# A change to a kernel

A Trainium2 kernel in raw Bass. Each change is traced through the code before it is run; then its result is given, and at the end why.

## The inputs

From the reference program:

~~~python
D_MODEL = 1024
BATCH = 1
SEQ = 1024
DEPTH = 1
DEC_BATCH = 8
DEC_SEQ = 1
PAST_LEN = 2048
PAGE_SIZE = 128
HEAD_DIM = 64
N_Q_HEADS = 8
N_KV_HEADS = 2
GQA_GROUP = N_Q_HEADS // N_KV_HEADS
ATTN_WIDTH = N_Q_HEADS * HEAD_DIM
KV_WIDTH = N_KV_HEADS * HEAD_DIM
WINDOW = 128
ROT_DIM = HEAD_DIM // 4
ROPE_THETA = 500000.0
N_REC_HEADS = 4
REC_DK = 128
REC_DV = 128
REC_WIDTH = N_REC_HEADS * REC_DK
REC_VWIDTH = N_REC_HEADS * REC_DV
REC_CHUNK = 64
MIX_WIDTH = ATTN_WIDTH + REC_VWIDTH
IN_SIZES = (ATTN_WIDTH, KV_WIDTH, KV_WIDTH, REC_WIDTH, REC_WIDTH, REC_VWIDTH, REC_VWIDTH)
IN_WIDTH = sum(IN_SIZES)
SPLIT_POINTS = tuple(int(s) for s in np.cumsum(IN_SIZES)[:-1])
D_FF = -(-8 * D_MODEL // (3 * 256)) * 256
EPS = 1e-6
kernel_name = 'hymba_swa_sink_hgrn2_decode_step'
F32 = jnp.float32
_drawn_inputs = setup_inputs
def setup_inputs(seed: int = 0) -> dict:
    key = jax.random.key(seed)
    ks = jax.random.split(key, 20)
    w_keep = min(WINDOW, PAST_LEN)
    nrm = jax.random.normal
    return {
        'x_prompt': nrm(ks[0], (BATCH, SEQ, D_MODEL), F32),
        'x_sample': nrm(ks[1], (DEC_BATCH, DEC_SEQ, D_MODEL), F32),
        'cache_k_win': nrm(ks[2], (DEPTH, DEC_BATCH, w_keep, N_KV_HEADS, HEAD_DIM), F32),
        'cache_v_win': nrm(ks[3], (DEPTH, DEC_BATCH, w_keep, N_KV_HEADS, HEAD_DIM), F32),
        'state_hgrn': 0.5 * nrm(ks[4], (DEPTH, DEC_BATCH, N_REC_HEADS, REC_DK, REC_DV), F32),
        'w_in': nrm(ks[5], (DEPTH, D_MODEL, IN_WIDTH), F32) * D_MODEL ** -0.5,
        'w_out': nrm(ks[6], (DEPTH, MIX_WIDTH, D_MODEL), F32) * MIX_WIDTH ** -0.5,
        'w_gate': nrm(ks[7], (DEPTH, D_MODEL, D_FF), F32) * D_MODEL ** -0.5,
        'w_up': nrm(ks[8], (DEPTH, D_MODEL, D_FF), F32) * D_MODEL ** -0.5,
        'w_down': nrm(ks[9], (DEPTH, D_FF, D_MODEL), F32) * D_FF ** -0.5,
        'norm_pre_mix': 1.0 + 0.02 * nrm(ks[10], (DEPTH, D_MODEL), F32),
        'norm_post_mix': 1.0 + 0.02 * nrm(ks[11], (DEPTH, D_MODEL), F32),
        'norm_pre_ffn': 1.0 + 0.02 * nrm(ks[12], (DEPTH, D_MODEL), F32),
        'norm_post_ffn': 1.0 + 0.02 * nrm(ks[13], (DEPTH, D_MODEL), F32),
        'attn_sinks': nrm(ks[14], (DEPTH, N_Q_HEADS), F32),
        'rec_lb': 0.5 * nrm(ks[15], (DEPTH + 1, REC_WIDTH), F32),
        'rec_out_norm': 1.0 + 0.02 * nrm(ks[16], (DEPTH, N_REC_HEADS, REC_DV), F32),
    }
def setup_inputs(seed=0):
    import zlib
    import numpy as np
    out = dict(_drawn_inputs(seed))
    spreads = {}
    factors = {'norm_post_mix': 3.39,
     'norm_pre_ffn': 3.478,
     'norm_post_ffn': 4.751,
     'attn_sinks': 3.609,
     'rec_out_norm': 3.352}
    for name, (base, spread) in spreads.items():
        noise = np.random.default_rng([zlib.crc32(name.encode()), seed]).standard_normal(out[name].shape)
        drawn = base * np.exp(spread * noise) if base else spread * noise
        out[name] = __import__('jax').numpy.asarray(drawn.astype(out[name].dtype))
    for name, factor in factors.items():
        out[name] = (out[name] * factor).astype(out[name].dtype)
    return out
~~~

## The kernel

This version passes the check below. Parts that the changes do not touch are left out, as marked.

~~~python
import math
import numpy as np
import concourse.bass as bass
from concourse import mybir
F32 = mybir.dt.float32
F32R = mybir.dt.float32r
U8 = mybir.dt.uint8
ALU = mybir.AluOpType
ACT = mybir.ActivationFunctionType
AX = mybir.AxisListType
P = 128
DM = 1024
SEQ, DECB = 1024, 8
ROWS = SEQ + DECB
KT = DM // P
HD, NQ, NKV = 64, 8, 2
GRP = NQ // NKV
WIN = 128
NREC, RD = 4, 128
DFF = 2816
FT = DFF // P
CH = 3
CW = ROWS // CH
NBLK = SEQ // P
RT = NBLK + 1
LEVELS = 7
# ... lines 27 to 31 left out
NEG = -1.0e30
# ... lines 33 to 35 left out
TILES = [("k", 0), ("v", 0)] + [("q", t) for t in range(4)]
# ... lines 37 to 39 left out
NIN = len(TILES)
NOUT = DM // P
N12 = NIN + NOUT
LEAD = 4
ORDER = [(n, c) for c in range(CH) for n in range(LEAD)] + [(n, c) for n in range(LEAD, NIN) for c in range(CH)]
UNITS = NIN * CH
LAST_UNIT = [max(u for u, (m, _) in enumerate(ORDER) if m == n) for n in range(NIN)]
NORM_ROWS = {0: (0, 1, 2), 1: (3,), 2: (4,), 3: (5,), 4: (6,), 5: (7,), 6: (8,)}
TICKS = 2 * UNITS
AT0 = 16
# ... lines 50 to 61 stand in the diff
    return (P * i, P if i < NBLK else DECB)
def shape_constants():
    ident = np.eye(P, dtype=np.float32)
    perm = np.zeros((P, P), np.float32)
    half = ROT // 2
    for b in range(0, P, HD):
        for d in range(half):
            perm[b + d + half, b + d] = -1.0
# ... lines 70 to 73 left out
    amask = np.where(band, 0.0, NEG).astype(np.float32)
# ... lines 75 to 80 left out
    cos, sin = np.ones((P, ROWS), np.float32), np.zeros((P, ROWS), np.float32)
# ... lines 82 to 85 left out
def build(nc, t_in, t_out):
# ... lines 87 to 96 left out
    mix, o = at("mix", [P, KT, ROWS], F32, o)
# ... lines 98 to 100 left out
    ident, o = at("ident", [P, P], F32, o)
# ... lines 102 to 112 left out
    rnorm = small("rnorm", [P, NREC])
# ... lines 114 to 152 left out
    amask, o = at("amask", [P, 2 * WIN], F32, o)
# ... lines 154 to 163 left out
    cos, oo = at("cos", [P, ROWS], F32, at_krow)
    sin, oo = at("sin", [P, ROWS], F32, oo)
    perm, _ = at("perm", [P, P], F32, at_krow - 2 * 4096 - 4064)
    kwin, _ = at("kwin", [P, P], F32, at_krow - 2 * 4096)
    lmask32, _ = at("lmask32", [P, LEVELS, P], F32, at_krow - 4096)
# ... lines 169 to 173 left out
    xr0b, _ = at("xr0b", [P, DM], F32, at_prob)
    hr0b, _ = at("hr0b", [P, DM], F32, at_krow - 2 * 4096)
# ... lines 176 to 181 left out
    gb0, _ = at("gb0", [P, DM], F32, at_hq)
# ... lines 183 to 188 left out
    ib, _ = at("ib", [DECB, DECB, P], F32, region + 8256)
    orn = hk
# ... lines 191 to 201 left out
    xr, o = at("xr", [P, 2, DM], F32, o)
    tr, o = at("tr", [P, 2, DM], F32, o)
# ... lines 204 to 206 left out
    x2r, o = at("x2r", [P, 2, DM], F32, o)
    assert o <= end - 2 * 4096
    x2b, _ = at("x2b", [P, RT, DM], F32, base)
# ... lines 210 to 218 left out
    pair = [nc.alloc_psum_tensor(f"pair{i}", [P, 2, 512], F32) for i in range(4)]
    bank = [pair[i // 2][:, i % 2, :] for i in range(8)]
    J = [bank[0], bank[1]]
    BS, BP, BO, BR = bank[2], bank[3], bank[4], bank[5]
    BL = [bank[6], bank[7]]
    NB = [bank[2], bank[3], bank[6], bank[7]]
    sems = {}
    def sem(name):
        if name not in sems:
            sems[name] = nc.alloc_semaphore(name)
        return sems[name]
# ... lines 230 to 241 left out
    def cols(c):
        return slice(CW * c, CW * c + CW)
# ... lines 244 to 248 left out
    def weight_parts(n):
        dst = raw[:, n % 2]
# ... lines 251 to 274 left out
    def unit_index(kind, m, c):
        return ORDER.index((TILES.index((kind, m)), c))
    def split_at(tick):
        out = [n for n, t in ((4, 19), (5, 21), (NIN, 118), (NIN + 1, 121), (NIN + 2, 124), (NIN + 3, 126), (NIN + 4, 128),
                              (NIN + 5, 130)) if t == tick]
        if tick % 6 == 1 and 6 <= tick // 6 + 2 < NIN:
            out.append(tick // 6 + 2)
        return sorted(out)
# ... lines 283 to 296 stand in the diff
        if d % 2 == 0:
            for step, i in (("PT", d // 2 - 1), ("OT", d // 2 - 2), ("S", d // 2)):
                if 0 <= i < NITEM:
# ... lines 300 to 303 left out
    def recurrence_steps(tick):
        out = []
        for h in range(NREC):
            d = tick - (HG0 + HGS * h)
            if d in (-4, -1):
                out.append(("it" + "ab"[d == -1], h))
            if d == -1:
                out.append(("prep", h))
            if d == 0:
# ... lines 313 to 325 stand in the diff
        out = []
        if tick % 2 == 1 and (tick - 3) // 2 in ROPE_UNITS and tick >= 3:
            out.append(("rot", ROPE_UNITS.index((tick - 3) // 2)))
        out += [("vt", n) for n, t in enumerate((12, 22, 24)) if t == tick]
# ... lines 330 to 332 left out
    def sample_steps(tick):
# ... lines 334 to 336 left out
        for h in range(NREC):
            d = tick - (SR0 + SRS * h)
            out += [(s, h) for s, v in (("r_turn", 0), ("r_outer", 2), ("r_o", 4)) if d == v]
        d = tick - (SR0 + SRS * NREC)
        out += [(s,) for s, v in (("r_rows", 0), ("r_cols", 2)) if d == v]
        return out
    def y_added(i):
        by_vector = i in Y_VECTOR
# ... lines 345 to 350 stand in the diff
    @blk.sync
    def _(sp):
        def load_x(i):
            if i >= 3:
                sp.wait_ge(sem("h_rows"), i - 2)
            sp.dma_start(xr_first(i), x_rows(i)).then_inc(sem(f"x0_in{i % 3}"), 16)
        def load_weight(n):
            if n >= 2:
                sp.wait_ge(sem("w_split"), n - 1)
            for dst, src in weight_parts(n):
                sp.dma_start(dst, src).then_inc(sem(f"raw_in{n % 2}"), 16)
        load_x(0)
        sp.dma_start(gb0[:], gain("norm_pre_mix")).then_inc(sem("g_in"), 16)
        sp.dma_start(ident[:], t_in["c_ident"]).then_inc(sem("id_in"), 16)
# ... lines 365 to 375 stand in the diff
            sp.dma_start(lbl[:, l, :], t_in["rec_lb"][l].rearrange("(h p) -> p h", p=P), allow_slow_non_contiguous=True).then_inc(sem("const_in"), 16)
        sp.dma_start(rnorm[:], t_in["rec_out_norm"][0].rearrange("h v -> v h"), allow_slow_non_contiguous=True).then_inc(sem("const_in"), 16)
        for b in range(DECB):
            sp.dma_start(sinkc[NQ * b:NQ * b + NQ, :], t_in["attn_sinks"].rearrange("o h -> h o"), allow_slow_non_contiguous=True).then_inc(sem("const_in"), 16)
        for i in range(6, RT):
            load_x(i)
        stores = 0
        for tick in range(TICKS):
# ... lines 384 to 391 left out
            if tick == AT0 + 2 * NITEM + 5:
                sp.wait_ge(sem("at_out"), NITEM)
                sp.wait_ge(sem("kw_out"), 1)
                for dst, cache, new in ((ks, "cache_k_win", kn_s), (vs, "cache_v_win", vrow[:, NBLK, :])):
                    sp.dma_start(dst[0:P - 1, :, :], t_in[cache][0, :, 1:WIN].rearrange("b w n d -> w b (n d)"))\
                      .then_inc(sem("win_in"), 16)
                    for b in range(DECB):
                        sp.dma_start(dst[P - 1:P, b, :], new[b:b + 1, :]).then_inc(sem("win_in"), 16)
            if tick == SA0:
                sp.wait_ge(sem("win_in"), WIN_LOADS)
                for src, dst in ((ks, "k_s"), (vs, "v_s")):
                    sp.dma_start(t_out[dst][0].rearrange("b w n d -> w b (n d)"), src[:]).then_inc(sem("stored"), 16)
            for step in sample_steps(tick + 1):
                if step[0] == "r_turn":
# ... lines 406 to 411 left out
                    sp.dma_start(st[:], t_in["state_hgrn"][0, :, h].rearrange("b k v -> k b v")).then_inc(sem("st_in"), 16)
# ... lines 413 to 449 left out
        for i in range(RT):
# ... lines 451 to 458 left out
            sp.wait_ge(sem("x2"), i + 1)
            r, w = rows_of(i)
            sp.dma_start(x2d[r:r + w, :], x2r[0:w, i % 2, :]).then_inc(sem(f"x2_out{i % 2}"), 16)
# ... lines 462 to 473 left out
        sp.wait_ge(sem("up_mm"), 6 * GROUPS)
# ... lines 475 to 477 left out
        sp.dma_start(x2b[0:DECB, NBLK, :], x2d[SEQ:ROWS, :]).then_inc(sem("x2_back1"), 16)
        for i in range(RT):
            sp.wait_ge(*y_added(i))
            sp.dma_start(y_rows(i), x2b[0:rows_of(i)[1], i, :]).then_inc(sem("y_out"), 16)
        sp.wait_ge(sem("y_out"), 16 * RT)
    @blk.gpsimd
    def _(pool):
        def weight_lo(n, slot=None):
            hi, lo = w_tiles(n) if slot is None else (w_hi[:, slot], w_lo[:, slot])
            pool.wait_ge(sem("w_hi_done"), n + 1)
            pool.tensor_tensor(lo, raw[:, (n if slot is None else slot) % 2], hi.bitcast(F32), ALU.subtract)\
                .then_inc(sem("w_split"), 1)
# ... lines 490 to 493 left out
        pool.wait_ge(sem("const_in"), NCONST)
        pool.tensor_copy(lmask[:], lmask32[:]).then_inc(sem("lmask_done"), 1)
        for tick in range(TICKS):
            for step in recurrence_steps(tick):
                if step[0] == "prep":
# ... lines 499 to 502 left out
                    for n in range(1, LEVELS + 1):
                        src = r_f[:, 0:SEQ] if n == 1 else g_level(n - 1)
                        if n > 1:
                            pool.wait_ge(sem("g_prod"), LEVELS * h + n - 1)
                        v = src.rearrange("p (b e) -> p b e", e=2)
# ... lines 508 to 515 stand in the diff
                .then_inc(sem("h_lo_done"), 1)
        def down_lo_tile(g, j):
            pool.wait_ge(sem("d_hi_done"), 2 * g + j + 1)
            pool.tensor_tensor(d_lo[:, j, :], draw[:, j, :], d_hi[:, j, :].bitcast(F32), ALU.subtract)\
# ... lines 520 to 535 stand in the diff
            if slot in DOWN_SLOTS:
                down_lo_tile(0, DOWN_SLOTS.index(slot))
        def down_lo(g):
# ... lines 539 to 555 left out
        for i in range(RT):
            if i not in Y_VECTOR:
# ... lines 558 to 560 left out
                pool.tensor_tensor(x2b[0:w, i, :], ty[0:w, i % 4, :], x2b[0:w, i, :], ALU.add).then_inc(sem("y_pool"), 1)
    @blk.scalar
    def _(act):
        def copy(out, in_):
            return act.activation(out, in_, ACT.Copy)
        def weight_hi(n, slot=None, count=None, used=None):
            hi = w_tiles(n)[0] if slot is None else w_hi[:, slot]
            part = (n if slot is None else slot) % 2
            act.wait_ge(sem(f"raw_in{part}"), raw_count[n] if count is None else count)
            if used is not None:
                act.wait_ge(sem(used[0]), used[1])
            elif NIN + 2 <= n < NIN + 6:
                act.wait_ge(sem("o_mm"), NREC)
                act.wait_ge(sem("s_os"), NREC)
                act.wait_ge(sem("st_out"), 16 * NREC)
                act.wait_ge(sem("stp_out"), 16 * NREC)
            elif n >= N12:
                act.wait_ge(sem("unit"), UNITS + 2 * NOUT + (0, 1, 6, 7)[n - N12] + 1)
            elif n >= NIN + 6:
                act.wait_ge(sem("unit"), LAST_UNIT[n - 8] + 1)
            elif n >= 4:
                act.wait_ge(sem("unit"), LAST_UNIT[n - 4] + 1)
            copy(hi, raw[:, part]).then_inc(sem("w_hi_done"), 1)
# ... lines 584 to 586 left out
        def squares(i):
            r, w = rows_of(i)
            act.wait_ge(sem(f"x0_in{i % 3}"), 16 * (i // 3 + 1))
            if i >= 3:
                act.wait_ge(sem("n_tr"), 2 * (i - 2))
            act.activation(hr_first(i), xr_first(i), ACT.Square, accum_out=ss[0:w, 0, i:i + 1]).then_inc(sem("n_ss"), 1)
            root(std[0:w, 0, i:i + 1], ss[0:w, 0, i:i + 1], 1.0 / DM, "n_ss", i + 1).then_inc(sem("n_std"), 1)
        def high(i, tr_sem, hi_sem, banks):
            r, w = rows_of(i)
            for kk in range(2):
                q = 2 * i + kk
                act.wait_ge(sem(tr_sem), q + 1)
                copy(act_hi[:, 4 * kk:4 * kk + 4, r:r + w],
                     banks[q % len(banks)].rearrange("p (k r) -> p k r", k=4)[:, :, 0:w]).then_inc(sem(hi_sem), 1)
# ... lines 601 to 604 left out
        def unit_read(u):
            kind, m, c = unit_of(u)
            act.wait_ge(sem("unit"), u + 1)
            src = J[u % 2][:, 0:CW]
            if kind == "k":
                copy(kraw[:, cols(c)], src).then_inc(sem("unit_act"), 1)
            elif kind == "v":
                copy(vt[:, cols(c)], src).then_inc(sem("unit_act"), 1)
            elif kind == "q":
                copy(mix[:, m, cols(c)], src).then_inc(sem("unit_act"), 1)
            elif kind == "ri":
# ... lines 616 to 620 left out
                copy(r_i[:, cols(c)], src).then_inc(sem("unit_act"), 1)
            else:
# ... lines 623 to 625 left out
                act.activation(th[:, s % 2, :], src, ACT.Tanh, scale=0.5).then_inc(sem("unit_act"), 1)
        def mix_high(c):
            act.wait_ge(sem("at_out"), NITEM)
            act.wait_ge(sem("s_mixed"), 1)
            copy(act_hi[:, 0:4, cols(c)], mix[:, 0:4, cols(c)]).then_inc(sem("mix_hi"), 1)
            act.wait_ge(sem("th_read"), units_before(SILU, UNITS - CH + c + 1))
            if c == CH - 1:
                act.wait_ge(sem("mix_done"), 1)
# ... lines 634 to 642 stand in the diff
                act.wait_ge(sem("lb_in"), 1)
                act.activation(lbt[:, 2:4, :], lbt[:, 0:2, :], ACT.Exp).then_inc(sem("lb_exp"), 1)
            for n in split_at(tick):
                weight_hi(n)
            for step in rot_steps(tick):
                if step[0] == "vt":
                    act.wait_ge(sem("v_turned"), step[1] + 1)
                    b0, n = V_GROUPS[step[1]]
                    if n == 4:
                        copy(vrow[:, b0:b0 + 4, :], BR.rearrange("p (b d) -> p b d", b=4)).then_inc(sem("v_rows"), 1)
                    else:
                        copy(vrow[0:DECB, b0, :], BR[0:DECB, 0:P]).then_inc(sem("v_rows"), 1)
                if step[0] == "kw":
                    act.wait_ge(sem("kw_mm"), 1)
                    copy(kn_s[:, :], BR[0:DECB, P:2 * P])
                    copy(kwin[:], BR[:, 0:P]).then_inc(sem("kw_out"), 1)
            for step, i in attention_steps(tick):
# ... lines 660 to 677 left out
                elif step == "OT":
                    act.wait_ge(sem("at_ot"), i + 1)
                    copy(mix[:, t, P * j:P * j + P], BO[:, P:2 * P]).then_inc(sem("at_out"), 1)
            for step in recurrence_steps(tick):
                h = step[1]
                if step[0] in ("ita", "itb"):
# ... lines 684 to 687 left out
                    copy(irow[:, 4 * a:4 * a + 4, :], BR.rearrange("p (b d) -> p b d", b=4)).then_inc(sem("i_rows"), 1)
                if step[0] in ("kta", "ktb"):
                    a = step[0] == "ktb"
                    act.wait_ge(sem("k_turned"), 2 * h + a + 1)
                    copy(krow[:, 4 * a:4 * a + 4, :], BR.rearrange("p (b d) -> p b d", b=4)).then_inc(sem("k_rows"), 1)
# ... lines 693 to 723 left out
                    act.activation(px[0:n, :], BP[0:n, 0:P], ACT.Square, accum_out=sst[0:n, 5:6]).then_inc(sem("so_ss"), 1)
                    root(sst[0:n, 6:7], sst[0:n, 5:6], 1.0 / (4 * RD), "so_ss", 1).then_inc(sem("so_std"), 1)
            if tick % 2:
# ... lines 727 to 734 stand in the diff
                act.wait_ge(sem("hf_done"), q - 1)
            act.activation(sg[:, e, :], bank[e][:, 0:CW], ACT.Silu).then_inc(sem("gate_done"), 1)
        def hidden_hi(q, j, c, e):
            act.wait_ge(sem("hf_done"), q + 1)
            copy(h_hi[:, j, cols(c)], hf[:, e, :]).then_inc(sem("h_hi_done"), 1)
        for slot in range(SLOTS):
            for step, i in row_steps(slot):
# ... lines 742 to 749 left out
                if step == "mid":
                    act.wait_ge(sem("x2"), i + 1)
# ... lines 752 to 754 left out
                if step == "in":
                    high(i, "h2_tr", "h2_hi", bank[6:8])
            if slot < 24:
                m, c = slot % NOUT, slot // NOUT
                u = UNITS + slot
# ... lines 760 to 766 stand in the diff
                if slot % 2 == 0:
                    gate(q, q % 2, q < 2)
                else:
                    hidden_hi(q, q % 2, q // 2, q % 2)
            if slot in DOWN_SLOTS:
                j = DOWN_SLOTS.index(slot)
                act.wait_ge(sem("h2_rows"), RT)
# ... lines 774 to 809 left out
    def _(pe):
# ... lines 811 to 827 left out
        def take_br(sem_name, value):
            nonlocal br_free
            if br_free is not None:
                pe.wait_ge(sem(br_free[0]), br_free[1])
            br_free = (sem_name, value)
        bl_free = None
        def take_bl(sem_name, value):
            nonlocal bl_free
            if bl_free is not None:
                pe.wait_ge(sem(bl_free[0]), bl_free[1])
            bl_free = (sem_name, value)
        for tick in range(TICKS):
            u, half = tick // 2, tick % 2
            n, c = ORDER[u]
            if half == 0:
# ... lines 843 to 845 left out
                if u < LEAD * CH:
                    pe.wait_ge(sem("n_lo"), 2 * min(RT, chunk_of_rows(c)))
# ... lines 848 to 852 left out
            mm = products(J[u % 2][:, 0:CW], w_tiles(n), c, 4 * half, 4 * half + 4)
            if half:
                mm.then_inc(sem("unit"), 1)
            for step in rot_steps(tick):
# ... lines 857 to 863 stand in the diff
                    src = kraw[:, cols(c)] if kind == "k" else mix[:, m, cols(c)]
                    take_br("rot_read", r + 1)
                    pe.matmul(BR[:, 0:CW], perm[:], src, start=True, stop=True).then_inc(sem("rot_mm"), 1)
                if step[0] == "vt":
                    b0, nb = V_GROUPS[step[1]]
                    pe.wait_ge(sem("unit_act"), unit_index("v", 0, 1 if step[1] == 0 else 2) + 1)
                    take_br("v_rows", step[1] + 1)
# ... lines 871 to 874 left out
                if step[0] == "kw":
                    pe.wait_ge(sem("rope"), ROPE_UNITS.index(unit_index("k", 0, 2)) + 1)
# ... lines 877 to 881 left out
            for step, i in attention_steps(tick):
                t, j, e = i // NBLK, i % NBLK, i % 2
                kbs = (1,) if j == 0 else (0, 1)
                if step == "S":
                    c = (P * (j + 1) - 1) // CW
                    pe.wait_ge(sem("rope"), 1 + max(ROPE_UNITS.index(unit_index(*x, c)) for x in (("k", 0), ("q", t))))
                    if i == 0:
                        pe.wait_ge(sem("n_lo"), 2 * RT)
# ... lines 890 to 892 left out
                    if j == 0:
                        pe.matmul(out[:, :, WIN:], mix[:, t, 0:P], kt2[:, :, 0:P], start=True, stop=True).then_inc(sem("at_s"), 1)
# ... lines 895 to 918 left out
            for step in recurrence_steps(tick):
# ... lines 920 to 958 left out
                if step[0] == "u":
# ... lines 960 to 962 left out
                    for c in range(NBLK):
                        mm = pe.matmul(BL[c // 4][:, P * (c % 4):P * (c % 4) + P], krow[:, c, :], irow[:, c, :], start=True, stop=True)
                    mm.then_inc(sem("u_mm"), 1)
                if step[0] == "o":
                    take_bl("o_norm", h + 1)
                    for c in range(NBLK):
                        out = BL[c // 4][:, P * (c % 4):P * (c % 4) + P]
                        mm = pe.matmul(out, ast[:, c, :], irow[:, c, :], start=True, stop=(c == 0))
# ... lines 971 to 984 stand in the diff
                    pe.wait_ge(sem("at_out"), NITEM)
                    for a, b in ((0, BS), (1, BP)):
                        for c in range(4):
                            mm = pe.transpose(b[:, P * c:P * c + P], ks[:, 4 * a + c, :], ident[:])
# ... lines 989 to 995 left out
                if step[0] == "s_turn":
                    pe.wait_ge(sem("s_scored"), 1)
                    pe.transpose(BP[0:DECB * NQ, 0:P], stx[:], ident[:]).then_inc(sem("s_turn"), 1)
                if step[0] == "s_back":
                    pe.wait_ge(sem("s_prob"), 1)
                    pe.transpose(BP[:, 0:DECB * NQ], px[:], ident[0:DECB * NQ, 0:DECB * NQ]).then_inc(sem("s_back"), 1)
# ... lines 1002 to 1028 left out
                if step[0] == "r_rows":
                    pe.wait_ge(sem("s_os"), NREC)
                    pe.transpose(BP[0:NREC * DECB, 0:P], o_s[:].rearrange("p h b -> p (h b)"), ident[:]).then_inc(sem("so_turned"), 1)
                if step[0] == "r_cols":
                    n = NREC * DECB
                    pe.wait_ge(sem("so_norm"), 1)
                    pe.transpose(BP[:, 0:n], px[0:n, :], ident[0:n, 0:n]).then_inc(sem("so_cols"), 1)
# ... lines 1036 to 1040 left out
        for slot in range(SLOTS):
            for step, i in row_steps(slot):
                if step == "out":
                    pe.wait_ge(sem("unit_act"), UNITS + NOUT * min(CH, (P * i + rows_of(i)[1] - 1) // CW + 1))
                    if i:
                        pe.wait_ge(sem("p_t"), i)
                    cols_to_rows(i, pair[2], "p_tr")
                if step == "in":
                    pe.wait_ge(sem("h2_rows"), i + 1)
                    rows_to_cols(tr[0:rows_of(i)[1], i % 2, :], i, bank[6:8], "h2_tr", "h2_lo")
            if slot < 24:
# ... lines 1052 to 1060 left out
                products(J[u % 2][:, 0:CW], w_tiles(n), c, 0, KT).then_inc(sem("unit"), 1)
            else:
# ... lines 1063 to 1066 left out
                if c == 0:
                    pe.wait_ge(sem("w_split"), N12 + 2 * j + k + 1)
# ... lines 1069 to 1073 left out
                products(bank[2 * k + q % 2][:, 0:CW], (w_hi[:, s4], w_lo[:, s4]), c, 0, KT).then_inc(sem(("gate_mm", "up_mm")[k]), 1)
        def up(g):
            for j in range(2):
                for c in range(CH):
                    q = 6 * g + 3 * j + c
                    e = (3 * j + c) % 2
                    for k in range(2):
                        if c == 0:
                            pe.wait_ge(sem("w_split"), 4 * g + (N12 + 2 * j + k + 1))
                        pe.wait_ge(sem(("gate_done", "hf_done")[k]), q - 1)
                        s4 = (N12 + 2 * j + k) % 4
                        products(bank[2 * k + e][:, 0:CW], (w_hi[:, s4], w_lo[:, s4]), c, 0, KT)\
# ... lines 1086 to 1107 stand in the diff
        down(0, True, False)
        with pe.Fori(1, GROUPS - 1) as g:
            up(g)
            down(g, False, False)
        up(GROUPS - 1)
        down(GROUPS - 1, False, True)
        for i in range(len(LAST_ROWS), RT):
            last_rows(i)
    @blk.vector
    def _(dve):
# ... lines 1118 to 1123 left out
        def norm_rows(i):
# ... lines 1125 to 1129 left out
            dve.scalar_tensor_tensor(out=hr_first(i), in0=xr_first(i), scalar=rstd[0:w, 0, i:i + 1],
                                     in1=gb0[0:w, :], op0=ALU.mult, op1=ALU.mult).then_inc(sem("h_rows"), 1)
        def low(i, hi_sem, lo_sem, banks):
            r, w = rows_of(i)
            for kk in range(2):
                q = 2 * i + kk
                dve.wait_ge(sem(hi_sem), q + 1)
                dve.tensor_tensor(act_lo[:, 4 * kk:4 * kk + 4, r:r + w],
                                  banks[q % len(banks)].rearrange("p (k r) -> p k r", k=4)[:, :, 0:w],
                                  act_hi[:, 4 * kk:4 * kk + 4, r:r + w].bitcast(F32), ALU.subtract).then_inc(sem(lo_sem), 1)
# ... lines 1140 to 1145 stand in the diff
            then(dve.tensor_scalar(nsink[:], sink[:], -1.0, None, ALU.mult))
            dve.wait_ge(sem("lb_exp"), 1)
            then(dve.tensor_tensor(lbt[:, 5, :], lbt[:, 2, :], lbt[:, 3, :], ALU.add))
            then(dve.reciprocal(lbt[:, 6, :], lbt[:, 5, :]))
            then(dve.tensor_tensor(lbt[:, 4, :], lbt[:, 2, :], lbt[:, 6, :], ALU.mult))
            then(dve.tensor_scalar(lbt[:, 5, :], lbt[:, 4, :], -0.5, 0.5, ALU.mult, ALU.add))
            then(dve.tensor_tensor(lbt[:, 6, :], lbt[:, 4, :], lbt[:, 5, :], ALU.add))
        f_scale, f_shift = lbt[:, 5, :], lbt[:, 6, :]
# ... lines 1154 to 1160 stand in the diff
            then(dve.tensor_tensor(x, x, cos[:, cols(c)], ALU.mult))
            ins = dve.tensor_tensor(tmp, BR[:, 0:CW], sin[:, cols(c)], ALU.mult)
            ins.then_inc(sem("rot_read"), 1)
            dve.wait_ge(sem("rot_read"), r + 1)
            if kind == "q":
                dve.tensor_tensor(x, x, tmp, ALU.add).then_inc(sem("rope"), 1)
            else:
# ... lines 1168 to 1170 left out
                dve.tensor_tensor(kt2[HD:P, 1, cols(c)], kraw[HD:P, cols(c)], tmp[HD:P, :], ALU.add).then_inc(sem("rope"), 1)
        sm_rope = hk
        def unit_read(u):
            kind, m, c = unit_of(u)
            src = J[u % 2][:, 0:CW]
            if kind == "ri":
                if c == CH - 1:
                    dve.wait_ge(sem("unit_act"), u + 1)
                    dve.tensor_copy(i_s[:, m, :], r_i[:, SEQ:ROWS]).then_inc(sem("s_saved"), 1)
# ... lines 1180 to 1183 left out
            if kind == "rf":
                if m and c == 0:
                    dve.wait_ge(sem("g_prod"), LEVELS * (m - 1) + 1)
                dve.tensor_scalar(r_f[:, cols(c)], th[:, s % 2, :], f_scale[:, m:m + 1], f_shift[:, m:m + 1],
                                  ALU.mult, ALU.add).then_inc(sem("th_read"), 1)
                dve.wait_ge(sem("th_read"), s + 1)
                if c == CH - 1:
                    dve.tensor_copy(f_s[:, m, :], r_f[:, SEQ:ROWS]).then_inc(sem("f_done"), 1)
                    dve.tensor_scalar(k_s[:, m, :], r_f[:, SEQ:ROWS], -1.0, 1.0, ALU.mult, ALU.add).then_inc(sem("ks_saved"), 1)
            elif kind == "rq":
                if m and c == 0:
                    dve.wait_ge(sem("diag_mm"), m)
                dve.scalar_tensor_tensor(out=r_q[:, cols(c)], in0=th[:, s % 2, :], scalar=1.0, in1=src,
                                         op0=ALU.add, op1=ALU.mult).then_inc(sem("th_read"), 1)
# ... lines 1198 to 1200 left out
            else:
                w = CW if c < CH - 1 else CW - DECB
                dve.scalar_tensor_tensor(out=th[:, s % 2, :], in0=th[:, s % 2, :], scalar=1.0, in1=src,
                                         op0=ALU.add, op1=ALU.mult).then_inc(sem("g_gate"), 1)
                dve.wait_ge(sem("g_gate"), units_before(("rg",), u) + 1)
                dve.wait_ge(sem("o_cols"), 2 * (m + 1))
                dst = mix[:, 4 + m, CW * c:CW * c + w]
                if c == CH - 1:
                    then(dve.tensor_copy(g_s[:, m, :], th[:, s % 2, w:CW]))
                dve.tensor_tensor(dst, dst, th[:, s % 2, 0:w], ALU.mult).then_inc(sem("th_read"), 1)
        def decay(h, n):
# ... lines 1212 to 1219 left out
            dve.tensor_tensor(qv[:, :, 1, :], qv[:, :, 1, :], bc(gv[:, :, 0].unsqueeze(2), [P, nb, hs]), ALU.mult)
            dve.tensor_tensor(kv[:, :, 0, :], kv[:, :, 0, :], bc(gv[:, :, 1].unsqueeze(2), [P, nb, hs]), ALU.mult)\
                .then_inc(sem("hq_step"), 1)
        def mix_low(c):
            for kk in range(2):
                dve.wait_ge(sem("mix_hi"), 2 * c + kk + 1)
                dve.tensor_tensor(act_lo[:, 4 * kk:4 * kk + 4, cols(c)], mix[:, 4 * kk:4 * kk + 4, cols(c)],
# ... lines 1227 to 1235 stand in the diff
                if step[0] == "rot":
                    rope(step[1])
            for step, i in attention_steps(tick):
                t, j, e = i // NBLK, i % NBLK, i % 2
                k0 = WIN if j == 0 else 0
                if step == "S":
# ... lines 1242 to 1250 left out
                    dve.tensor_tensor(tsum[:, e, :], sink[:, t:t + GRP + 1:GRP], negm[:, e, :], ALU.add).then_inc(sem("at_max"), 1)
# ... lines 1252 to 1255 left out
                elif step == "PV":
# ... lines 1257 to 1259 left out
                    dve.tensor_tensor(orow[:], BO[:, 0:P].rearrange("p (g d) -> p g d", g=2),
                                      bc(rden[:, e, :].unsqueeze(2), [P, 2, HD]), ALU.mult).then_inc(sem("at_or"), 1)
            for step in recurrence_steps(tick):
                h = step[1]
                if step[0] == "prep":
                    dve.wait_ge(sem("f_done"), h + 1)
                    if h:
                        dve.wait_ge(sem("o_turned"), 2 * h)
                    dve.tensor_tensor(hq[:], r_q[:, 0:SEQ], r_f[:, 0:SEQ], ALU.mult)
                    dve.tensor_scalar(hk[:], r_f[:, 0:SEQ], -1.0, 1.0, ALU.mult, ALU.add).then_inc(sem("hq_prep"), 1)
# ... lines 1270 to 1280 left out
                if step[0] == "level":
# ... lines 1282 to 1289 left out
                    dve.copy_predicated(av[:, :, :, 1, :], bc(mv.unsqueeze(1), [P, NBLK, nb, hs]),
                                        BL[n % 2].rearrange("p (c b s) -> p c b s", c=NBLK, s=hs)).then_inc(sem("level_read"), 1)
# ... lines 1292 to 1307 left out
                if step[0] == "o":
                    dve.wait_ge(sem("o_std"), h + 1)
                    then(dve.reciprocal(orstd[:], ostd[:]))
                    then(dve.tensor_scalar(orstd[:], orstd[:], 0.25, None, ALU.mult))
                    for a in range(2):
                        ins = dve.tensor_tensor(orn[:, 4 * P * a:4 * P * a + 4 * P].rearrange("p (b t) -> p b t", b=4),
# ... lines 1314 to 1324 stand in the diff
                    dve.wait_ge(sem("qp_zero"), 1)
                    dve.wait_ge(sem("at_out"), NITEM)
                    for g in range(NKV):
                        ins = dve.tensor_copy(qp[HD * g:HD * g + HD, :, GRP * g:GRP * g + GRP].rearrange("p b t -> p t b"),
                                              mix[HD * g:HD * g + HD, 0:GRP, SEQ:ROWS])
                    ins.then_inc(sem("qp_done"), 1)
                if step[0] == "s_turn":
# ... lines 1332 to 1335 left out
                    dve.tensor_tensor(sst[0:n, 2:3], sinkc[:, 0:1], sst[0:n, 1:2], ALU.add).then_inc(sem("s_max"), 1)
# ... lines 1337 to 1339 left out
                    dve.tensor_scalar(px[:], px[:], sst[0:n, 4:5], None, ALU.mult).then_inc(sem("s_prob"), 1)
# ... lines 1341 to 1346 left out
                if step[0] == "r_turn":
# ... lines 1348 to 1353 left out
                    dve.tensor_tensor(ib[:], bc(ki[:, 1, :].unsqueeze(1), [DECB, DECB, P]),
                                      bc(ident[0:DECB, 0:DECB].unsqueeze(2), [DECB, DECB, P]), ALU.mult).then_inc(sem("s_ib"), 1)
                if step[0] == "r_outer":
                    h = step[1]
                    dve.wait_ge(sem("s_outer"), h + 1)
                    for a, b in ((0, BS), (1, BO)):
                        dve.tensor_tensor(st[:, 4 * a:4 * a + 4, :], st[:, 4 * a:4 * a + 4, :], b.rearrange("p (b d) -> p b d", b=4),
                                          ALU.add).then_inc(sem("s_state"), 1)
# ... lines 1362 to 1365 left out
                if step[0] == "r_rows":
# ... lines 1367 to 1369 left out
                    dve.tensor_scalar(px[0:n, :], BP[0:n, 0:P], sst[0:n, 7:8], 0.25, ALU.mult, ALU.mult).then_inc(sem("so_norm"), 1)
# ... lines 1371 to 1375 left out
            if tick % 2:
                unit_read(tick // 2)
                c = tick // 2 - (UNITS - CH)
                if c == CH - 1:
                    dve.tensor_tensor(mix[:, 4:8, SEQ:ROWS], o_s[:], g_s[:], ALU.mult).then_inc(sem("mix_done"), 1)
                if c >= 0:
                    mix_low(c)
        def hidden(q, e, first=False):
            dve.wait_ge(sem("up_mm"), q + 1)
            dve.wait_ge(sem("gate_done"), q + 1)
            if not first:
                dve.wait_ge(sem("h_lo_done"), q - 1)
            dve.tensor_tensor(hf[:, e, :], bank[2 + e][:, 0:CW], sg[:, e, :], ALU.mult).then_inc(sem("hf_done"), 1)
        for slot in range(SLOTS):
            for step, i in row_steps(slot):
                r, w = rows_of(i)
                if step == "out":
                    dve.wait_ge(sem("p_std"), i + 1)
                    then(dve.reciprocal(rstd[0:w, 0, i:i + 1], std[0:w, 0, i:i + 1]))
                    if i == 0:
                        dve.wait_ge(sem("g_in"), 48)
# ... lines 1397 to 1402 stand in the diff
                    dve.scalar_tensor_tensor(out=tr[0:w, i % 2, :], in0=x2r[0:w, i % 2, :], scalar=rstd[0:w, 1, i:i + 1],
                                             in1=gb2[0:w, :], op0=ALU.mult, op1=ALU.mult).then_inc(sem("h2_rows"), 1)
                if step == "in":
                    low(i, "h2_hi", "h2_lo", bank[6:8])
# ... lines 1407 to 1409 left out
        def last_rows(i):
            r, w = rows_of(i)
            dve.wait_ge(sem("y_std"), i + 1)
            then(dve.reciprocal(rstd[0:w, 1, i:i + 1], std[0:w, 1, i:i + 1]))
            if i == 0:
                dve.wait_ge(sem("g_in"), 64)
            dve.scalar_tensor_tensor(out=ty[0:w, i % 4, :].rearrange("p (a b) -> p a b", a=2), in0=pair[i % 2][0:w, :, :],
                                     scalar=rstd[0:w, 1, i:i + 1], in1=gbl[0:w, :].rearrange("p (a b) -> p a b", a=2),
                                     op0=ALU.mult, op1=ALU.mult).then_inc(sem("y_t"), 1)
            if i in Y_VECTOR:
                dve.wait_ge(sem("y_t"), i + 1)
                dve.wait_ge(*x2_back(i))
                dve.tensor_tensor(x2b[0:w, i, :], ty[0:w, i % 4, :], x2b[0:w, i, :], ALU.add).then_inc(sem("y_vector"), 1)
        def up(g):
            for j in range(2):
                for c in range(CH):
                    hidden(6 * g + (3 * j + c), (3 * j + c) % 2)
# ... lines 1427 to 1441 stand in the diff
        with dve.Fori(1, GROUPS - 1) as g:
            up(g)
            down(g)
        up(GROUPS - 1)
        down(GROUPS - 1, False, True)
        for i in range(len(LAST_ROWS), RT):
            last_rows(i)
# ... lines 1449 to 1452 left out
def kernel(**inputs):
# ... lines 1454 to 1458 left out
    t_in = {name: nc.dram_tensor(f"{name}_dram", a.shape, mybir.dt.from_np(a.dtype), kind="ExternalInput").ap()
# ... lines 1460 to 1464 left out
~~~

## The check

Each version is built for the chip and then run in the instruction-level simulator with its race detector on. The run must end, and the outputs must be finite and agree with the reference within bounds. A version can fail by a data race, a semaphore race, a deadlock, NaN or inf, wrong values, a read of memory that it has not written, or a refusal by the build. The simulator fills memory that was never written with NaN and refuses most reads of bytes that still belong to an earlier tile.

## Change 1, to the kernel above

~~~diff
--- before.py
+++ after.py
@@ -50,12 +50,15 @@
 NITEM = 4 * NBLK
 HG0, HGS = 55, 18
 SA0 = 88
-SR0, SRS = 98, 6
+SR0, SRS = 99, 6
 SLOTS = 24 + 12
 ROW_OUT = (9, 11, 17, 19, 21, 24, 25, 27, 29)
 ROW_IN = (12, 14, 20, 22, 24, 27, 28, 30, 32)
 DOWN_SLOTS = (33, 34)
-LAST_ROWS = [(1, 1), (1, 3), (2, 1), (2, 3), (2, 5)]
+CHUNKS = tuple((CW * c, CW) for c in range(CH))
+LAST_CHUNKS = ((0, CW), (CW, CW), (2 * CW, 7 * P - 2 * CW), (7 * P, ROWS - 7 * P))
+LAST_ROWS = [(1, 1), (1, 3), (2, 1), (2, 3), (2, 6), (3, 1), (3, 5)]
+X2_VECTOR = (5, 8)
 Y_VECTOR = (6, 8)
 GROUPS = FT // 2
 def rows_of(i):
@@ -283,14 +286,14 @@
     def row_steps(slot):
         return ([("in", i) for i in range(RT) if ROW_IN[i] == slot] + [("mid", i) for i in range(RT) if ROW_OUT[i] + 1 == slot]
                 + [("out", i) for i in range(RT) if ROW_OUT[i] == slot])
-    def first_tiles(slot):
-        return [N12 + k for k, v in enumerate((19, 20, 23, 24)) if v == slot]
+    def slot_tiles(slot):
+        return [NIN + 6 + k for k, v in enumerate((1, 3, 19, 20, 23, 24)) if v == slot]
     def chunk_of_rows(c):
         return -(-CW * (c + 1) // P)
     SILU = ("rq", "rg", "rf")
     ROPE = ("k", "q")
     WIN_LOADS = 2 * (1 + DECB) * 16
-    NCONST = 8 * 16 + DECB * 16 + 16
+    NCONST = 5 * 16 + DECB * 16 + 16
     def attention_steps(tick):
         d = tick - AT0
         out = []
@@ -313,13 +316,13 @@
                 out.append(("diag", h))
             if 1 <= d <= LEVELS:
                 out.append(("level", h, d - 1))
-            out += [(s, h) for s, v in (("kta", 9), ("ktb", 10), ("u", 11), ("o", 13), ("ota", 15), ("otb", 16)) if d == v]
+            out += [(s, h) for s, v in (("kta", 9), ("ktb", 10), ("u", 11), ("o", 13), ("ot", 16)) if d == v]
         return out
     def br_uses():
         out = []
         for tick in range(TICKS):
             out += rot_steps(tick)
-            out += [("br", s) for s in recurrence_steps(tick) if s[0] in ("ita", "itb", "kta", "ktb", "ota", "otb")]
+            out += [("br", s) for s in recurrence_steps(tick) if s[0] in ("ita", "itb", "kta", "ktb")]
         return out
     ROPE_UNITS = [u for u in range(UNITS) if unit_of(u)[0] in ROPE]
     def rot_steps(tick):
@@ -345,6 +348,14 @@
         return sem("y_vector" if by_vector else "y_pool"), sum((k in Y_VECTOR) == by_vector for k in range(i + 1))
     def x2_back(i):
         return (sem("x2_back0"), 16) if i < 4 else (sem("x2_back1"), 32)
+    def add_x(eng, i):
+        w = rows_of(i)[1]
+        eng.wait_ge(sem("p_t"), i + 1)
+        eng.wait_ge(sem(f"x_in{i % 2}"), 16 * (i // 2 + 1))
+        if i >= 2:
+            eng.wait_ge(sem(f"x2_out{i % 2}"), 16 * (i // 2))
+            eng.wait_ge(sem("h2_rows"), i - 1)
+        eng.tensor_tensor(x2r[0:w, i % 2, :], tr[0:w, i % 2, :], xr[0:w, i % 2, :], ALU.add).then_inc(sem("x2"), 1)
     V_GROUPS = [(0, 4), (4, 4), (8, 1)]
     block = nc.Block()
     blk = block.__enter__()
@@ -365,11 +376,15 @@
         load_x(1)
         load_x(2)
         load_weight(0)
-        for i in range(3, 6):
-            load_x(i)
-            load_weight(i - 2)
-        for dst, src in ((perm[:], t_in["c_perm"]), (amask[:], t_in["c_amask"]), (lmask32[:], t_in["c_lmask"]),
-                         (cos[:], t_in["c_cos"]), (sin[:], t_in["c_sin"]),
+        load_x(3)
+        load_weight(1)
+        load_x(4)
+        for dst, src in ((perm[:], t_in["c_perm"]), (cos[:], t_in["c_cos"]), (sin[:], t_in["c_sin"])):
+            sp.dma_start(dst, src).then_inc(sem("rot_in"), 16)
+        load_weight(2)
+        load_x(5)
+        load_weight(3)
+        for dst, src in ((amask[:], t_in["c_amask"]), (lmask32[:], t_in["c_lmask"]),
                          (sink[:], t_in["attn_sinks"].partition_broadcast(P).rearrange("p o h -> p (o h)"))):
             sp.dma_start(dst, src).then_inc(sem("const_in"), 16)
         for l in range(2):
@@ -508,8 +523,6 @@
                         pool.tensor_tensor(g_level(n), v[:, :, 0], v[:, :, 1], ALU.mult).then_inc(sem("g_prod"), 1)
             for n in split_at(tick):
                 weight_lo(n)
-        for n in range(NIN + 6, N12):
-            weight_lo(n)
         def hidden_lo(q, j, c, e):
             pool.wait_ge(sem("h_hi_done"), q + 1)
             pool.tensor_tensor(h_lo[:, j, cols(c)], hf[:, e, :], h_hi[:, j, cols(c)].bitcast(F32), ALU.subtract)\
@@ -520,16 +533,10 @@
                 .then_inc(sem("d_split"), 1)
         for slot in range(SLOTS):
             for step, i in row_steps(slot):
-                if step == "out":
-                    r, w = rows_of(i)
-                    pool.wait_ge(sem("p_t"), i + 1)
-                    pool.wait_ge(sem(f"x_in{i % 2}"), 16 * (i // 2 + 1))
-                    if i >= 2:
-                        pool.wait_ge(sem(f"x2_out{i % 2}"), 16 * (i // 2))
-                        pool.wait_ge(sem("h2_rows"), i - 1)
-                    pool.tensor_tensor(x2r[0:w, i % 2, :], tr[0:w, i % 2, :], xr[0:w, i % 2, :], ALU.add).then_inc(sem("x2"), 1)
-            for n in first_tiles(slot):
-                weight_lo(n, n % 4)
+                if step == "out" and i not in X2_VECTOR:
+                    add_x(pool, i)
+            for n in slot_tiles(slot):
+                weight_lo(n)
             if slot >= 24 and slot % 2:
                 q = (slot - 24) // 2
                 hidden_lo(q, q % 2, q // 2, q % 2)
@@ -634,9 +641,12 @@
             copy(act_hi[:, 4:8, cols(c)], mix[:, 4:8, cols(c)]).then_inc(sem("mix_hi"), 1)
         for tick in range(TICKS):
             for i in NORM_ROWS.get(tick // 2, ()) if tick % 2 == 0 else ():
+                if i == 2:
+                    high(i, "n_tr", "n_hi", NB)
                 if 2 <= i + 1 < RT:
                     squares(i + 1)
-                high(i, "n_tr", "n_hi", NB)
+                if i != 2:
+                    high(i, "n_tr", "n_hi", NB)
                 if 1 <= i <= LEAD:
                     weight_hi(i - 1)
             if tick == AT0:
@@ -727,8 +737,6 @@
                 unit_read(tick // 2)
                 if tick // 2 >= UNITS - CH:
                     mix_high(tick // 2 - (UNITS - CH))
-        for n in range(NIN + 6, N12):
-            weight_hi(n)
         def gate(q, e, first=False):
             act.wait_ge(sem("gate_mm"), q + 1)
             if not first:
@@ -760,7 +768,7 @@
                 act.wait_ge(sem("unit"), u + 1)
                 act.wait_ge(sem("mix_lo"), 2 * c + 2)
                 copy(mix[:, m, cols(c)], J[u % 2][:, 0:CW]).then_inc(sem("unit_act"), 1)
-            for n in first_tiles(slot):
+            for n in slot_tiles(slot):
                 weight_hi(n)
             if slot >= 24:
                 q = (slot - 24) // 2
@@ -857,7 +865,7 @@
                 if step[0] == "rot":
                     r = step[1]
                     if r == 0:
-                        pe.wait_ge(sem("const_in"), NCONST - 0)
+                        pe.wait_ge(sem("rot_in"), 48)
                     v = ROPE_UNITS[r]
                     kind, m, c = unit_of(v)
                     pe.wait_ge(sem("unit_act"), v + 1)
@@ -971,14 +979,13 @@
                         if c:
                             mm = pe.matmul(out, hq[:, P * c:P * c + P], states[:, c, :], start=False, stop=True)
                     mm.then_inc(sem("o_mm"), 1)
-                if step[0] in ("ota", "otb"):
-                    a = step[0] == "otb"
-                    pe.wait_ge(sem("o_norm"), h + 1)
-                    take_br("o_cols", 2 * h + a + 1)
-                    for b in range(4):
-                        c = 4 * a + b
-                        mm = pe.transpose(BR[:, P * b:P * b + P], orn[:, P * c:P * c + P], ident[:])
-                    mm.then_inc(sem("o_turned"), 1)
+                if step[0] == "ot":
+                    take_bl("o_cols", 2 * h + 2)
+                    for a in range(2):
+                        for b in range(4):
+                            c = 4 * a + b
+                            mm = pe.transpose(BL[a][:, P * b:P * b + P], orn[:, P * c:P * c + P], ident[:])
+                        mm.then_inc(sem("o_turned"), 1)
             for step in sample_steps(tick):
                 if step[0] == "ks_t":
                     pe.wait_ge(sem("win_in"), WIN_LOADS)
@@ -1086,22 +1093,22 @@
                             .then_inc(sem(("gate_mm", "up_mm")[k]), 1)
         def down(g, first, last):
             pe.wait_ge(sem("d_split"), 2 * g + 2)
-            for c in range(CH):
-                pe.wait_ge(sem("h_lo_done"), 2 * c + 2 if first else 6 * g + (4 + c))
+            for c, (c0, cw) in enumerate(LAST_CHUNKS if last else CHUNKS):
+                pe.wait_ge(sem("h_lo_done"), 2 * c + 2 if first else 6 * g + (4 + min(c, CH - 1)))
                 for m in range(KT):
                     v = KT * c + m
                     if not (first and v < 4):
                         pe.wait_ge(sem("acc_done"), 24 * g + (v - 3))
                     for j in range(2):
                         for s, (a, b) in enumerate(((d_hi, h_hi), (d_hi, h_lo), (d_lo, h_hi))):
-                            mm = pe.matmul(bank[4 + v % 4][:, 0:CW], a[:, j, P * m:P * m + P], b[:, j, cols(c)],
+                            mm = pe.matmul(bank[4 + v % 4][:, 0:cw], a[:, j, P * m:P * m + P], b[:, j, c0:c0 + cw],
                                            start=(j == 0 and s == 0), stop=(j == 1 and s == 2))
                     mm.then_inc(sem("down_mm"), 1)
                     if last and (c, m) in LAST_ROWS:
                         last_rows(LAST_ROWS.index((c, m)))
         def last_rows(i):
             r, w = rows_of(i)
-            pe.wait_ge(sem("acc_done"), 24 * (GROUPS - 1) + KT * ((r + w - 1) // CW + 1))
+            pe.wait_ge(sem("acc_done"), 24 * (GROUPS - 1) + KT * (1 + max(c for c, (c0, _) in enumerate(LAST_CHUNKS) if c0 < r + w)))
             if i >= 2:
                 pe.wait_ge(sem("y_t"), i - 1)
             cols_to_rows(i, pair[i % 2], "y_tr")
@@ -1140,6 +1147,7 @@
         norm_rows(0)
         norm_rows(1)
         def lower_bound():
+            dve.wait_ge(sem("const_in"), NCONST)
             then(dve.tensor_tensor(lbt[:, 4, :], lbl[:, 0, :], lbl[:, 1, :], ALU.max))
             dve.tensor_tensor(lbt[:, 0, :], lbl[:, 0, :], lbt[:, 4, :], ALU.subtract)
             dve.tensor_tensor(lbt[:, 1, :], lbl[:, 1, :], lbt[:, 4, :], ALU.subtract).then_inc(sem("lb_in"), 1)
@@ -1154,7 +1162,7 @@
         def rope(r):
             kind, m, c = unit_of(ROPE_UNITS[r])
             if r == 0:
-                dve.wait_ge(sem("const_in"), NCONST)
+                dve.wait_ge(sem("rot_in"), 48)
             dve.wait_ge(sem("rot_mm"), r + 1)
             x = kraw[:, cols(c)] if kind == "k" else mix[:, m, cols(c)]
             tmp = sm_rope[:, 0:CW]
@@ -1227,9 +1235,12 @@
                                   act_hi[:, 4 * kk:4 * kk + 4, cols(c)].bitcast(F32), ALU.subtract).then_inc(sem("mix_lo"), 1)
         for tick in range(TICKS):
             for i in NORM_ROWS.get(tick // 2, ()) if tick % 2 == 0 else ():
+                if i == 2:
+                    low(i, "n_hi", "n_lo", NB)
                 if 2 <= i + 1 < RT:
                     norm_rows(i + 1)
-                low(i, "n_hi", "n_lo", NB)
+                if i != 2:
+                    low(i, "n_hi", "n_lo", NB)
             if tick == AT0:
                 lower_bound()
             for step in rot_steps(tick):
@@ -1314,11 +1325,11 @@
                                                 BL[a].rearrange("p (b t) -> p b t", b=4),
                                                 bc(orstd[:, 4 * a:4 * a + 4].unsqueeze(2), [P, 4, P]), ALU.mult)
                     ins.then_inc(sem("o_norm"), 1)
-                if step[0] in ("ota", "otb"):
-                    a = step[0] == "otb"
-                    dve.wait_ge(sem("o_turned"), 2 * h + a + 1)
-                    dve.tensor_scalar(mix[:, 4 + h, 4 * P * a:4 * P * a + 4 * P], BR, rnorm[:, h:h + 1], None, ALU.mult)\
-                        .then_inc(sem("o_cols"), 1)
+                if step[0] == "ot":
+                    for a in range(2):
+                        dve.wait_ge(sem("o_turned"), 2 * h + a + 1)
+                        dve.tensor_scalar(mix[:, 4 + h, 4 * P * a:4 * P * a + 4 * P], BL[a], rnorm[:, h:h + 1], None, ALU.mult)\
+                            .then_inc(sem("o_cols"), 1)
             for step in sample_steps(tick):
                 n = DECB * NQ
                 if step[0] == "ks_t":
@@ -1397,6 +1408,8 @@
                     dve.scalar_tensor_tensor(out=tr[0:w, i % 2, :].rearrange("p (a b) -> p a b", a=2), in0=pair[2][0:w, :, :],
                                              scalar=rstd[0:w, 0, i:i + 1], in1=gbl[0:w, :].rearrange("p (a b) -> p a b", a=2),
                                              op0=ALU.mult, op1=ALU.mult).then_inc(sem("p_t"), 1)
+                    if i in X2_VECTOR:
+                        add_x(dve, i)
                 if step == "mid":
                     dve.wait_ge(sem("q_std"), i + 1)
                     then(dve.reciprocal(rstd[0:w, 1, i:i + 1], std[0:w, 1, i:i + 1]))
@@ -1427,15 +1440,15 @@
         def down(g, first=False, last=False):
             if not first:
                 dve.wait_ge(sem("acc_done"), 24 * g)
-            for c in range(CH):
+            for c, (c0, cw) in enumerate(LAST_CHUNKS if last else CHUNKS):
                 for m in range(KT):
                     v = KT * c + m
                     dve.wait_ge(sem("down_mm"), 24 * g + (v + 1))
-                    src = bank[4 + v % 4][:, 0:CW]
+                    src, acc = bank[4 + v % 4][:, 0:cw], mix[:, m, c0:c0 + cw]
                     if first:
-                        dve.tensor_copy(mix[:, m, cols(c)], src).then_inc(sem("acc_done"), 1)
+                        dve.tensor_copy(acc, src).then_inc(sem("acc_done"), 1)
                     else:
-                        dve.tensor_tensor(mix[:, m, cols(c)], mix[:, m, cols(c)], src, ALU.add).then_inc(sem("acc_done"), 1)
+                        dve.tensor_tensor(acc, acc, src, ALU.add).then_inc(sem("acc_done"), 1)
                     if last and (c, m - 2) in LAST_ROWS:
                         last_rows(LAST_ROWS.index((c, m - 2)))
         down(0, True)
~~~

### Trace

1. Hunks in order.
   - Constants: SR0 98→99; CHUNKS and LAST_CHUNKS added; LAST_ROWS 5→7 entries; X2_VECTOR = (5, 8).
   - slot_tiles replaces first_tiles and adds tiles 28 and 29 at slots 1 and 3.
   - NCONST 8→5 units.
   - ota/otb become one "ot" at d=16, moved from BR to BL.
   - add_x: shared by pool and dve; touches tr, xr, x2r and sem x2.
   - sp loads: perm, cos and sin move earlier under rot_in.
   - pool and act: post-tick splits removed, slot_tiles used instead.
   - act and dve: high/low of row 2 go before squares/norm_rows of row 3.
   - PE and dve waits: rot_in 48; lower_bound waits const_in.
   - PE and dve down: four chunks in the last group; last_rows acc_done bound recomputed.

2. SR0. r_turn runs at 99, 105, 111, 117; r_o at 103 to 121; r_rows at 123; r_cols at 125. Does act's `sem("s_os"), NREC` wait for tile 24 (tick 124) come too early? The last r_o is at 121 and the last "o" at 109+13 = 122, both below 124. `mix_done` is made at tick 131, after r_cols. The store lines are left out. Nothing printed conflicts.

3. slot_tiles. NIN = 22 and N12 = 30 (six named tiles plus four kinds by four heads, matching `ORDER`'s uses). The tuple (1,3,19,20,23,24) maps to tiles 28..33. PE reads tile 28 at slot 6 and tile 29 at slot 7. Act splits 28 after unit 67 and 29 after unit 69, and PE reaches those units with tiles 23 and 25, split by tick 126. Pool now uses `w_tiles(n)` instead of `n % 4` for tiles 30..33. Act already wrote hi through `w_tiles(n)[0]` for them, and raw parity is the same: 30%2 = (30%4)%2. The body of w_tiles is left out. For the raw buffers, load 30 waits w_split 29, which pool's slot 1 gives before any row work at slot 9. No cycle.

4. Constants. const_in now counts amask, lmask32, sink (3), lbl (2), rnorm (1) and sinkc (8): 14·16 = 224. NCONST = 80+128+16 = 224. rot_in is 3·16 = 48. Dve's first printed use of lbl is behind `dve.wait_ge(sem("const_in"), NCONST)` in lower_bound at tick 16, ahead of the attention steps of that tick. Act waits lb_in at the same point.

5. Load order. Could load_weight(2) before load_x(5) block? It waits w_split 1, which needs act's weight_hi(0) after high(1), hence rows 0 and 1 only. It was already ahead of load_x(5). Perm, cos and sin are issued after h_rows 2 instead of 3. The x buffers rotate modulo 3 up to row 8, so an overlap there would not depend on that one row. Part of the layout is left out.

6. Row 2 swap. Dve's low(2) waits n_hi 5 and 6, which need h_rows 3, given by norm_rows(2) in the i=1 pass. Act's high(2) waits n_tr 5, with no need of squares(3). Closed.

7. "ot" on BL. `take_bl("o_cols", 2 * h + 2)` waits the previous taker's mark, ("o_norm", h+1) from "o" at d=13, so dve has read BL and written orn. No printed head step falls on BL between d=13 and 16, as the next head is then at -5..-2. Dve reads BL[0] after o_turned 2h+1 while PE writes BL[1], another bank. Prep of the next head still waits o_turned 2h. Two increments per head remain, and rg's `o_cols` 2(m+1) is met at d=16.

8. add_x: can x2 increments from pool and dve swap? Pool adds rows 0-4, 6, 7; dve adds 5 and 8. Dve's mid(4) at slot 22 waits q_std 5, behind act's `x2` 5, before out(5) at slot 24. Mid(5) comes before out(6) in slot 25, so p_t 7 follows x2 6. Mid(7) at 28 precedes out(8) at 29. The counts are ordered. For row 5, x2_out1 ≥ 32 is rows 1 and 3; for row 8, x2_out0 ≥ 64 is rows 0, 2, 4, 6. Each mark is met by earlier stores. Dve reads its own tr only after p_t i+1, which serves the need for a semaphore on a same-engine read-after-write that the Trainium skill's VectorE page states.

9. Last down chunks. Widths are 344, 344, 896-688 = 208 and 1032-896 = 136, all under 512. v runs 0..31. h_lo_done for c=3 is 6g+6, the group's last value. Other groups keep 24 tiles. Row bounds: rows 0-1 wait 8, rows 2-4 wait 16, row 5 (end 768 > 688) waits 24, row 6 (end 896, not > 896) waits 24, rows 7-8 wait 32. These are right.

10. Are all last rows called on both engines? PE calls at `(c, m) in LAST_ROWS`: rows 0..6 at (1,1), (1,3), (2,1), (2,3), (2,6), (3,1), (3,5), all with m ≤ 7. Dve calls at `(c, m - 2) in LAST_ROWS`, so m must be entry+2:
   - row 0 at (1,3), row 1 at (1,5);
   - row 2 at (2,3), row 3 at (2,5);
   - row 4 at (2,8): m stops at KT-1 = 7, so this never occurs;
   - row 5 at (3,3), row 6 at (3,7).
   The closing loop is `range(len(LAST_ROWS), RT)` = 7, 8. Dve therefore never runs last_rows(4). The old last entry (2,5) gave m = 7, the limit.

11. Following y_t, which dve alone increments in the printed code. Rows 0-3 bring it to 4. Row 5 waits y_std 6 and brings it to 5. PE's last_rows(6) waits `y_t` 5 and proceeds; act's row-4 statistics are already complete through y_std 6, so pair[0] is not overwritten under that reader. Row 6 brings y_t to 6. Since 6 is in Y_VECTOR, dve then executes `dve.wait_ge(sem("y_t"), i + 1)` with the value 7. Only dve's own later row 7 could raise it. The wait is never met.

12. Consequences. PE's last_rows(8) waits y_t 7 and stops too. sp's final `y_out` 16·9 is not reached. Pool's row 4 would add a ty slot that dve has not filled for row 4, giving wrong values, but the run does not end to compare them.

13. Weighing. Steps 2-9 show no printed fault; their riskiest access is x2 with two incrementing engines, held by mid's q_std chain. The skipped row 4 is certain on every schedule, and its first blocking effect is dve waiting for y_t 7 with 6 available. The forecast is a hang in the final rows.

Verdict before the run: it deadlocks (chance of passing: 2 in 100).

### Result

The version deadlocked.

~~~text
DeadlockException: Deadlock detected!
simulate(): machine quiescent with 21 timeline(s) still parked — deadlock:
  Core 0: DVE waits for an instruction of its own.
  The program has branches, so an instruction said to be still to come may never run.
  Core 0: DVE is stuck at I-9248 (EventSemaphore, just before kernel.py:1435): y_t (Sem149) is 6 and must be >= 7. DVE I-9253 (TensorScalarPtr, kernel.py:1429) would add 1, but comes 3 instructions after this wait, on the same engine; 1 more instruction would add to it.
  Core 0: ACT is stuck at I-1964 (EventSemaphore, just before kernel.py:814): y_tr (Sem204) is
~~~

## Trying a fix

Steps 10 and 11 found it: DVE's stuck wait, y_t 6 against 7, is row 6's, one short because entry (2, 6) needs m = 8 and row 4 is skipped. ACT's y_tr line is cut. Every other entry has m at most 5; only this one needs mending.

~~~diff
--- before.py
+++ after.py
@@ -58,5 +58,5 @@
 CHUNKS = tuple((CW * c, CW) for c in range(CH))
 LAST_CHUNKS = ((0, CW), (CW, CW), (2 * CW, 7 * P - 2 * CW), (7 * P, ROWS - 7 * P))
-LAST_ROWS = [(1, 1), (1, 3), (2, 1), (2, 3), (2, 6), (3, 1), (3, 5)]
+LAST_ROWS = [(1, 1), (1, 3), (2, 1), (2, 3), (2, 5), (3, 1), (3, 5)]
 X2_VECTOR = (5, 8)
 Y_VECTOR = (6, 8)
~~~

With (2, 5), the vector engine runs row 4 at (2, 7), so y_t is 5 after row 4 and 7 after row 6. PE's row 4 needs acc_done 16 of the last group and y_t 3, both reachable before its next products. Row 5 needs acc_done 24, given just before row 4's vector work. The risk is a hidden fault in the left-out scalar code or in the tail, which the hang cut off. Chance of passing: 88 in 100.

The patched version passed the check.

The pass confirms that DVE's calls for all nine rows complete and that no fault in the tail shows; the patched version was not run on a chip. The patch cures the fault. It gives up the later place of row 4 on PE, back after m = 5. The other place is DVE's `(c, m - 2)`: an offset of 1 would also reach row 4, untried. No hunk was tested alone.

## Why change 1 failed

A row is finished only if both engines issue it. PE looks the table up by `(c, m)` and DVE by `(c, m - 2)` inside `for m in range(KT)`, so an entry's m must not exceed KT - 3. The table before the change kept to that limit.

By the code's own counts no other engine raises y_t, so a chip would hang as well (not run).

The trace in hindsight. The forecast was right, for the right cause; steps 10 and 11 decided it. One detail of step 5 is false: `weight_hi(0)` does not need rows 0 and 1 only, because ACT runs `squares(2)` before `high(1)` in the i = 1 pass and so also waits for row 2's load. Its conclusion stands, since `load_x(2)` is issued before `load_weight(0)`. Step 11's "Only dve's own later row 7" leaves out row 8, which would also raise y_t, but it too stands behind the wait. The deadlock did not clear the remaining hunks, but the patched version passes with them. Steps 2, 3, 5 and 11 lean partly on left-out lines (stores, `w_tiles`, layout, and ACT's row statistics that raise `y_std`). Step 12's `ty` slot that dve has not filled for pool's row 4 also rests on left-out waits and was not reported; the patched version issues row 4 on DVE, so it lacks that fault.

To carry over. When a table of loop positions that two engines read gains or changes an entry, and one engine looks it up at an offset, evaluate each entry plus the offset against the inner loop's range, and count the calls on both engines.
